# A change to a kernel

A Trainium2 kernel in raw Bass. Each change is traced through the code before it is run; then its result is given, and at the end why.

## The inputs

From the reference program:

~~~python
D_MODEL = 1024
BATCH = 1
SEQ = 512
DEPTH = 1
GLA_HEADS = 4
GLA_DK = 64
GLA_DV = 128
GLA_LOWRANK = 16
GLA_GATE_NORM = 16.0
GLA_CHUNK = 64
SWA_HEADS = 8
SWA_KV_HEADS = 2
SWA_HD = 64
WINDOW = 128
ROPE_THETA = 500000.0
ROPE_DIMS = SWA_HD // 4
N_GROUPS = 4
EXPERTS_PER_GROUP = 8
TOP_K_IN_GROUP = 2
D_EXPERT = 256
EPS = 1e-6
GLA_WIDTH = GLA_HEADS * GLA_DV
SWA_WIDTH = SWA_HEADS * SWA_HD
MIX_WIDTH = GLA_WIDTH + SWA_WIDTH
IN_SIZES = (GLA_HEADS * GLA_DK,
            GLA_HEADS * GLA_DK,
            GLA_WIDTH,
            GLA_WIDTH,
            GLA_LOWRANK,
            SWA_WIDTH,
            SWA_KV_HEADS * SWA_HD,
            SWA_KV_HEADS * SWA_HD)
IN_WIDTH = sum(IN_SIZES)
kernel_name = "hymba_gla_swa_sink_hier_moe_adaln"
_drawn_inputs = setup_inputs
def setup_inputs(seed: int = 0) -> dict:
    key = jax.random.key(seed)
    ks = jax.random.split(key, 24)
    D, L = D_MODEL, DEPTH
    nrm = lambda k, shape, s: jax.random.normal(k, shape, jnp.float32) * s
    return {
        "x": nrm(ks[0], (BATCH, SEQ, D), 1.0),
        "c": nrm(ks[1], (BATCH, D), 1.0),
        "positions": (jnp.arange(SEQ, dtype=jnp.int32)[None, :]
                      + jax.random.randint(ks[2], (BATCH, 1), 0, 1024, dtype=jnp.int32)),
        "ada_w": nrm(ks[3], (L, D, 6 * D), D ** -0.5),
        "ada_b": nrm(ks[4], (L, 6 * D), 0.02),
        "norm_mix_g": 1.0 + nrm(ks[5], (L, D), 0.02),
        "w_in": nrm(ks[6], (L, D, IN_WIDTH), D ** -0.5),
        "gla_w_a2": nrm(ks[7], (L, GLA_LOWRANK, GLA_HEADS * GLA_DK), GLA_LOWRANK ** -0.5),
        "gla_b_a2": nrm(ks[8], (L, GLA_HEADS * GLA_DK), 0.02),
        "gla_norm_g": 1.0 + nrm(ks[9], (L, GLA_HEADS, GLA_DV), 0.02),
        "swa_sinks": nrm(ks[10], (L, SWA_HEADS), 0.5),
        "w_out": nrm(ks[11], (L, MIX_WIDTH, D), MIX_WIDTH ** -0.5),
        "norm_ffn_g": 1.0 + nrm(ks[12], (L, D), 0.02),
        "w_grp": nrm(ks[13], (L, D, N_GROUPS), D ** -0.5),
        "b_grp": nrm(ks[14], (L, N_GROUPS), 0.01),
        "w_exp": nrm(ks[15], (L, D, N_GROUPS * EXPERTS_PER_GROUP), D ** -0.5),
        "b_exp": nrm(ks[16], (L, N_GROUPS * EXPERTS_PER_GROUP), 0.01),
        "w_gate": nrm(ks[17], (L, N_GROUPS, EXPERTS_PER_GROUP, D, D_EXPERT), D ** -0.5),
        "w_up": nrm(ks[18], (L, N_GROUPS, EXPERTS_PER_GROUP, D, D_EXPERT), D ** -0.5),
        "w_down": nrm(ks[19], (L, N_GROUPS, EXPERTS_PER_GROUP, D_EXPERT, D), D_EXPERT ** -0.5),
        "final_norm_g": 1.0 + nrm(ks[20], (D,), 0.02),
    }
def setup_inputs(seed=0):
    import zlib
    import numpy as np
    out = dict(_drawn_inputs(seed))
    spreads = {}
    factors = {'gla_b_a2': 5.789,
     'gla_norm_g': 7.24,
     'swa_sinks': 17.935,
     'b_grp': 20.055,
     'b_exp': 20.404,
     'final_norm_g': 9.08,
     'norm_ffn_g': 4.301}
    for name, (base, spread) in spreads.items():
        noise = np.random.default_rng([zlib.crc32(name.encode()), seed]).standard_normal(out[name].shape)
        drawn = base * np.exp(spread * noise) if base else spread * noise
        out[name] = __import__('jax').numpy.asarray(drawn.astype(out[name].dtype))
    for name, factor in factors.items():
        out[name] = (out[name] * factor).astype(out[name].dtype)
    return out
~~~

## The kernel

This version passes the check below. Parts that the changes do not touch are left out, as marked.

~~~python
from contextlib import ExitStack
import numpy as np
import concourse.bass as bass
from concourse import mybir
P = 128
SEQ, D = 512, 1024
NB = SEQ // P
KD = D // P
GH, DK, DV, RANK = 4, 64, 128, 16
CHUNK = 64
SH, SKV, HD = 8, 2, 64
ROPE = HD // 4
# ... lines 13 to 15 left out
NE = NG * EPG
F = 256
FC = F // P
# ... lines 19 to 24 left out
WIN = CSV + SKV * HD
CHUNKS = [(CA, CA + 512), (CA + 512, WIN), (CQ, CV), (CV, CG), (CG, CA)]
NCH = len(CHUNKS)
PARTS = [1, 0, 2, 4, 3, 5]
PC = 512
NPC = 2 * len(PARTS)
KH = KD // 2
TILE = 64
DEEP = SEQ // TILE - 1
ROWS = SEQ
# ... lines 35 to 42 stand in the diff
AX = mybir.AxisListType.X
def _projected(n, first, second, mods=()):
    last = n + 1 == NB
    return ([first, ("gla_decay", n), ("probs_turn", n), second, *mods, ("gla_operands", n)] +
            ([] if last else [("attn_turn", n + 1)]) + [("attn_value", n), ("gla_scores", n)] +
            ([("gate_scale", 0), ("mix_turn", 0)] if last else [("attn_score", n + 1)]) + [("gla_output", n)] +
# ... lines 49 to 70 left out
def layer_kernel(nc, x, c, positions, ada_w, ada_b, norm_mix_g, w_in, gla_w_a2, gla_b_a2, gla_norm_g,
                 swa_sinks, w_out, norm_ffn_g, w_grp, b_grp, w_exp, b_exp, w_gate, w_up, w_down,
                 final_norm_g, out):
    h_rows = nc.dram_tensor("h_rows", [2 * SEQ, D], F32, kind="Internal").ap()
    y_rows = nc.dram_tensor("y_rows", [2 * SEQ, D], F32, kind="Internal").ap()
    table = nc.dram_tensor("pair_table", [ROWS * NE, 1], I32, kind="Internal").ap()
    with ExitStack() as ctx:
        def sb(name, shape, dt=F32):
            return ctx.enter_context(nc.sbuf_tensor(name, shape, dt))
        def sem(name):
            return ctx.enter_context(nc.semaphore(name))
        CW = [hi - lo for lo, hi in CHUNKS]
        ring = sb("ring", [P, KD * WIN])
# ... lines 84 to 90 left out
        wide = sb("wide", [P, KD * D])
# ... lines 92 to 98 left out
        hreg = sb("hreg", [P, KD * SEQ])
# ... lines 100 to 117 left out
        gkT = shared(2, 2048, 256).rearrange("p (h t) -> p h t", h=2)
        aT = shared(2, 2304, 512).rearrange("p (h t) -> p h t", h=GH)
# ... lines 120 to 128 stand in the diff
        skT = sb("skT", [P, SKV, NB, P])
        lowT = sb("lowT", [32, SEQ])
        wa2 = sb("wa2", [RANK + 1, GH * DK])
        fin_g = amp_f
        gt_fh = gt_f[:, 0:D // 2]
# ... lines 134 to 154 left out
        ps = [ctx.enter_context(nc.psum_tensor(f"ps{i}", [P, 512], F32)) for i in range(8)]
# ... lines 156 to 197 left out
        squares2, mean2, rstd2, h_ready = (
            sem(n) for n in ('squares2', 'mean2', 'rstd2', 'h_ready'))
        h_st0, h_st1, h_st2, h_st3 = (
            sem(n) for n in ('h_st0', 'h_st1', 'h_st2', 'h_st3'))
        h_turned, h_col = (
            sem(n) for n in ('h_turned', 'h_col'))
        logits_ready, logits_read, pairs_marked, places_ready = (
            sem(n) for n in ('logits_ready', 'logits_read', 'pairs_marked', 'places_ready'))
        slot_ready, router_step, router_exps, table_set = (
# ... lines 207 to 218 stand in the diff
            sem(n) for n in ('scat0', 'scat1', 'scat2', 'scat3'))
        e_turned, e_tokens_dve, e_tokens_act, e_gate_up = (
            sem(n) for n in ('e_turned', 'e_tokens_dve', 'e_tokens_act', 'e_gate_up'))
        e_silu, e_act, e_act_turned, e_act_copied = (
# ... lines 223 to 231 stand in the diff
            sem(n) for n in ('y_in3', 'y1_added', 'y2_added', 'y_squared'))
        y_mean, y_rstd, ynorm, out_done = (
# ... lines 234 to 237 left out
        x_v = x.rearrange("a (b p) d -> (a b) p d", p=P)
        out_v = out.rearrange("a (b p) d -> (a b) p d", p=P)
# ... lines 240 to 252 stand in the diff
        scat = [scat0, scat1, scat2, scat3]
        hb = hreg[:, 0:2 * D].rearrange("p (a d) -> p a d", a=2)
        hcT = hreg[:, 2 * D:3 * D].rearrange("p (k t) -> p k t", k=KD)
        rt = hreg[:, 3 * D:4 * D]
        mixT = [ring[:, at_c[0] + i * D:at_c[0] + (i + 1) * D].rearrange("p (k t) -> p k t", k=KD) for i in range(2)]
        sq2t = ring[:, at_c[0] + 2 * D:at_c[0] + 3 * D]
# ... lines 259 to 268 left out
        pair_i = sb("pair_i", [P, 2 * NB], I32)
        halves = sb("halves", [P, 1])
        nths = rt[:, 924:924 + XT]
        depths = rt[:, 940:940 + DEEP]
        extra_i = rt[:, 948:949].bitcast(I32)
        xtile_i = rt[:, 950:950 + 2 * XT].bitcast(I32).rearrange("p (a n) -> p a n", a=2)
# ... lines 275 to 282 stand in the diff
        def take(n):
            EOFF[0] += n
# ... lines 285 to 291 stand in the diff
        xmask = take(XT * NE).rearrange("p (t n) -> p t n", t=XT)
        xdeep = take(DEEP * NE).rearrange("p (n m) -> p n m", n=NE)
        assert EOFF[0] <= NB * WIN
        padt = shared(1, 2048, ROWS * NE // P // 2).bitcast(I32)
        mo_t = shared(0, 3 * D, D)
        y_sb = [[ring[:, (2 * b + r) * D:(2 * b + r + 1) * D] for r in range(2)] for b in range(NB)]
# ... lines 298 to 311 left out
        def _(sp):
# ... lines 313 to 345 left out
            win(4)
            piece(11)
# ... lines 348 to 411 stand in the diff
                        .then_inc(y_in[r][b], 16)
            for b in range(NB):
# ... lines 414 to 419 left out
        def _(pool):
# ... lines 421 to 469 left out
            pool.dma_start(table.rearrange("(p a n) o -> p a (n o)", p=P, a=2),
                           padt.unsqueeze(1).broadcast_to([P, 2, ROWS * NE // P // 2])).then_inc(table_out, 16)
            for st in MIXER_ORDER:
# ... lines 473 to 476 left out
                elif st[0] == "places":
# ... lines 478 to 481 left out
                    for i in (b, NB + b):
                        pool.indirect_dma_start(
                            out=table, out_offset=bass.IndirectOffsetOnAxis(ap=slot_i[:, i:i + 1], axis=0),
                            in_=pair_i[:, i:i + 1], in_offset=None).then_inc(ids_out, 16)
                elif st == ("out_proj", 3, 0):
                    pool.wait_ge(mix_copied, 2 * NB)
                    for i in range(2):
                        pool.memset(hg[i], 0.0).then_inc(hg_init, 1)
                    pool.iota(depths, pattern=[[TILE, DEEP]], base=TILE, channel_multiplier=0, **imp)\
# ... lines 491 to 502 stand in the diff
            last_half = pool.to_reg(4 * SEQ - 1)
            def hold():
                pool.sem_inc(dma_let, 1)
            def gather(from_ids, into, done):
                pool.indirect_dma_start(out=into, out_offset=None, in_=h_rows,
                                        in_offset=bass.IndirectOffsetOnAxis(ap=from_ids, axis=0),
                                        bounds_check=last_row, oob_is_err=False).then_inc(done, 16)
            def scatter(at, src, done):
# ... lines 511 to 563 stand in the diff
        @block.scalar
        def _(act):
# ... lines 566 to 599 left out
            for st in MIXER_ORDER:
                kind = st[0]
                if kind in ("proj", "mod"):
# ... lines 603 to 610 left out
                    else:
                        i = st[1]
                        part, cols = PARTS[i // 2], slice((i % 2) * PC, (i % 2 + 1) * PC)
# ... lines 614 to 616 left out
                        if part == 5:
                            rows = slice((i % 2) * TILE, (i % 2 + 1) * TILE)
                            act.activation(gt_fh[rows, :], ps[bank_of(st)][rows, :], ACT.Copy).then_inc(turn_free, 1)
                        else:
                            act.activation(dst[:, cols], ps[bank_of(st)][:, :], ACT.Copy).then_inc(turn_free, 1)
                elif kind == "low_turn":
                    act.wait_ge(low_turned, 1)
                    act.activation(lowT[0:RANK, :], ps[7][0:RANK, :], ACT.Copy).then_inc(low_ready, 1)
# ... lines 625 to 635 left out
                elif kind == "attn_turn":
# ... lines 637 to 640 left out
                    for kv in range(SKV):
                        for half in range(2):
                            act.activation(skT[half * HD:(half + 1) * HD, kv, n, :], ps[4][kv * HD:(kv + 1) * HD, 0:P],
                                           ACT.Copy).then_inc(attn_copied, 1)
# ... lines 645 to 652 left out
                elif kind == "probs_turn":
                    n = st[1]
                    for i in range(1, 4, 2):
                        act.wait_ge(probs_turned, 4 * n + i + 1)
                        if n == 0:
                            act.activation(probsT[:, 2 * i:2 * i + 2, 1, :],
                                           ps[3 + i][:, :].rearrange("p (h c q) -> p h c q", h=2, c=2)[:, :, 1, :],
                                           ACT.Copy).then_inc(probs_copied, 1)
                        else:
                            act.activation(probsT[:, 2 * i:2 * i + 2, :, :],
                                           ps[3 + i][:, :].rearrange("p (h c q) -> p h c q", h=2, c=2),
                                           ACT.Copy).then_inc(probs_copied, 1)
# ... lines 665 to 687 left out
                elif kind == "gate":
                    b = st[1]
                    act.wait_ge(turn_free, TURN[("proj", 4, b)] + 1)
                    act.activation(proj[:, b, CG:CA], proj[:, b, CG:CA], ACT.Silu).then_inc(gate_ready, 1)
# ... lines 692 to 696 left out
                elif kind == "out_proj":
                    b, i = st[1:]
                    cols = slice(512 * i, 512 * (i + 1))
                    act.wait_ge(x1_done, 2 * b + i + 1)
                    act.activation(sq2t[:, cols], xres[:, b, cols], ACT.Square, scale=D ** -0.5,
# ... lines 702 to 707 stand in the diff
                                       ACT.Copy).then_inc(h_col, 1)
                elif kind == "gla_output":
# ... lines 710 to 713 left out
                    act.activation(osq, ps[2][:, :], ACT.Square).then_inc(gla_squared, 1)
            act.wait_ge(router_step, 1)
# ... lines 716 to 721 stand in the diff
                    .then_inc(e_tokens_act, 1)
            def silu(e, u):
                act.wait_ge(e_gate_up, e + 1)
                act.activation(sg[u % 2], ps[2 + u % 2][0:TILE, 0:F], ACT.Silu).then_inc(e_silu, 1)
            def hidden(e, u):
# ... lines 727 to 756 stand in the diff
                for i in range(2):
                    cols = slice(512 * i, 512 * (i + 1))
                    act.wait_ge(y2_added, 2 * b + i + 1)
                    act.activation(y_sb[b][0][:, cols], xres[:, b, cols], ACT.Square, scale=D ** -0.5,
                                   accum_out=ssq[:, 8 + 4 * i + b:9 + 4 * i + b]).then_inc(y_squared, 1)
        @block.vector
        def _(dve):
            links = [0]
            def link(ins):
                links[0] += 1
                ins.then_inc(chain, 1)
                dve.wait_ge(chain, links[0])
# ... lines 769 to 773 left out
            def piece(i):
# ... lines 775 to 780 left out
                for k in range(KD):
# ... lines 782 to 790 left out
                    else:
                        dve.wait_ge(ada_rows, KD * n + k - 1)
                        dve.scalar_tensor_tensor(out=to, in0=w, scalar=csil[:, k:k + 1], in1=to,
                                                 op0=ALU.mult, op1=ALU.add).then_inc(ada_rows, 1)
                dve.wait_ge(brow_in, 16 * (n + 1))
                dve.wait_ge(ada_rows, KD * n + KD - 1)
                dve.tensor_tensor(a[0:1, :], a[0:1, :], brow, ALU.add).then_inc(bias_added, 1)
                dve.wait_ge(ada_rows, KD * (n + 1))
                dve.wait_ge(bias_added, n + 1)
                dve.tensor_tensor(a, a, acc2, ALU.add).then_inc(acc_ready, 1)
            piece(0)
            dve.wait_ge(ssq_ready, NB)
            dve.tensor_scalar(ssq[:, 0:NB], ssq[:, 0:NB], 1.0 / D, EPS, ALU.mult, ALU.add).then_inc(mean1_ready, 1)
            for half in range(2):
# ... lines 805 to 814 left out
                dve.scalar_tensor_tensor(out=mcol[:, 3, cols], in0=mcol[:, 0, cols], scalar=1.0, in1=mcol[:, 2, cols],
                                         op0=ALU.add, op1=ALU.mult).then_inc(col_vec, 1)
                dve.wait_ge(col_vec, half + 1)
                for k in (4 * half, 4 * half + 2):
                    dve.wait_ge(x_turned, k + 1)
                    dve.tensor_scalar(hT[:, k, :], ps[X_BANK[k]][:, :], mcol[:, 3, k:k + 1], mcol[:, 1, k:k + 1],
                                      ALU.mult, ALU.add).then_inc(h_dve, 1)
# ... lines 822 to 836 left out
            dve.tensor_scalar(ang[:, 1, :], ang[:, 1, :], float(np.pi / 2), None, ALU.add).then_inc(ang_ready, 1)
# ... lines 838 to 850 left out
            for st in MIXER_ORDER:
# ... lines 852 to 946 left out
                elif kind == "gla_scores":
# ... lines 948 to 955 left out
                    for h in range(GH):
                        dve.scalar_tensor_tensor(out=state[CHUNK:P, h, :], in0=state[0:CHUNK, h, :],
                                                 scalar=dec[0:CHUNK, 2 * h:2 * h + 1], in1=kv[0:CHUNK, h, :],
                                                 op0=ALU.mult, op1=ALU.add).then_inc(gla_state, 1)
# ... lines 960 to 971 left out
                elif kind == "out_proj":
# ... lines 973 to 978 left out
                    dve.tensor_tensor(xres[:, b, cols], xres[:, b, cols], t, ALU.add).then_inc(x1_done, 1)
                elif kind == "norm2":
                    b = st[1]
                    dve.wait_ge(squares2, 2 * b + 2)
                    dve.scalar_tensor_tensor(out=ssq[:, 8 + b:9 + b], in0=ssq[:, 8 + b:9 + b], scalar=EPS,
                                             in1=ssq[:, 12 + b:13 + b], op0=ALU.add, op1=ALU.add).then_inc(mean2, 1)
                    dve.wait_ge(rstd2, b + 1)
                    if b >= 2:
                        dve.wait_ge(h_stored[b - 2], 2 * 16)
                        dve.wait_ge(h_turned, 2 * (b - 1))
                    for i in range(2):
                        cols = slice(512 * i, 512 * (i + 1))
                        link(dve.scalar_tensor_tensor(out=hb[:, b % 2, cols], in0=xres[:, b, cols],
                                                      scalar=rstd[:, 8 + b:9 + b], in1=amp_f[:, cols],
                                                      op0=ALU.mult, op1=ALU.mult))
                        dve.tensor_tensor(hb[:, b % 2, cols], hb[:, b % 2, cols], sh_f[:, cols], ALU.add)\
                            .then_inc(h_ready, 1)
                elif kind == "router":
                    b = st[1]
                    dve.wait_ge(logits_ready, b + 1)
                    dve.tensor_tensor(lg[:, b, :], ps[0][:, 0:NR], br[:, :], ALU.add).then_inc(logits_read, 1)
# ... lines 1000 to 1011 left out
                    dve.tensor_tensor(cnt[:, b, :], oh1[:, b, :], oh2[:, b, :], ALU.add).then_inc(pairs_marked, 1)
                elif kind == "places":
# ... lines 1014 to 1019 left out
                    place = rt[:, 40:48].rearrange("p (r b) -> p b r", r=2)[:, b, :]
# ... lines 1021 to 1023 left out
                elif kind == "gla_output":
# ... lines 1025 to 1027 left out
                    for h in range(GH):
                        dve.scalar_tensor_tensor(out=state[0:CHUNK, h, :], in0=state[CHUNK:P, h, :],
                                                 scalar=dec[CHUNK:P, 2 * h + 1:2 * h + 2], in1=kv[CHUNK:P, h, :],
                                                 op0=ALU.mult, op1=ALU.add).then_inc(gla_state, 1)
# ... lines 1032 to 1045 left out
            dve.wait_ge(hg_init, 4)
            link(dve.tensor_tensor(xdeep, ps[2][:, 0:NE].unsqueeze(2).broadcast_to([P, NE, DEEP]),
                                   depths.unsqueeze(1).broadcast_to([P, NE, DEEP]), ALU.is_gt))
            dve.tensor_reduce(more, xdeep, AX, ALU.add).then_inc(router_step, 1)
            dve.wait_ge(router_step, 3)
            link(dve.tensor_tensor_scan(runs, ones[:, 0:NE], more, 0.0, ALU.mult, ALU.add))
            link(dve.tensor_copy(extra_i, runs[:, NE - 1:NE]))
# ... lines 1053 to 1058 stand in the diff
            link(dve.tensor_scalar(xcol[:, 3, :], xcol[:, 2, :], float(TILE * NE), float(TILE * NE),
                                   ALU.mult, ALU.add))
            link(dve.tensor_copy(xtile_i[:, 0, :], xcol[:, 0, :]))
            dve.tensor_copy(xtile_i[:, 1, :], xcol[:, 3, :]).then_inc(extra_ready, 1)
# ... lines 1063 to 1068 left out
            def turn(n, i):
                dve.wait_ge(e_turned, n + 1)
                dve.tensor_copy(heT[i][:, 0:4, :], ps[0][:, :].rearrange("p (k t) -> p k t", k=4))\
                    .then_inc(e_tokens_dve, 1)
# ... lines 1073 to 1111 stand in the diff
                for i in range(2):
                    cols = slice(512 * i, 512 * (i + 1))
                    dve.scalar_tensor_tensor(out=y1[:, cols], in0=y1[:, cols], scalar=topw[:, 0, b:b + 1],
                                             in1=xres[:, b, cols], op0=ALU.mult, op1=ALU.add).then_inc(y1_added, 1)
                for i in range(2):
# ... lines 1117 to 1120 left out
                    dve.scalar_tensor_tensor(out=xres[:, b, cols], in0=y2[:, cols], scalar=topw[:, 1, b:b + 1],
                                             in1=y1[:, cols], op0=ALU.mult, op1=ALU.add).then_inc(y2_added, 1)
            def finish(b):
                dve.wait_ge(y_squared, 2 * b + 2)
                dve.scalar_tensor_tensor(out=ssq[:, 8 + b:9 + b], in0=ssq[:, 8 + b:9 + b], scalar=EPS,
                                         in1=ssq[:, 12 + b:13 + b], op0=ALU.add, op1=ALU.add).then_inc(y_mean, 1)
# ... lines 1127 to 1139 left out
        def _(pe):
# ... lines 1141 to 1180 left out
            for st in MIXER_ORDER:
# ... lines 1182 to 1326 left out
                elif kind == "h_turn":
# ... lines 1328 to 1331 left out
                    for i in range(2):
                        pe.wait_ge(h_ready, 2 * b + i + 1)
# ... lines 1334 to 1336 left out
                        mm.then_inc(h_turned, 1)
# ... lines 1338 to 1352 left out
                elif kind == "places":
# ... lines 1354 to 1359 left out
                    here = ps[place_bank(b)][:, 0:NE]
                    for a in range(b):
                        pe.matmul(here, ones[:, :], cnt[:, a, :], start=a == 0, stop=False)
                    pe.matmul(here, ustrict[:, :], cnt[:, b, :], start=b == 0, stop=True).then_inc(places_ready, 1)
# ... lines 1364 to 1369 left out
            def turn_tile(src, done):
                for i in range(2):
                    for k in range(4 * i, 4 * i + 4):
                        rows = src.rearrange("t (p k) -> t k p", k=KD)[:, k, :]
                        mm = pe.transpose(ps[i][:, (k % 4) * P:(k % 4 + 1) * P], rows, ident[:, :])
                mm.then_inc(done, 1)
            def gate_up(bank, w, hx, done):
                for k in range(KD):
                    pe.matmul(ps[bank][0:TILE, 0:F], hx[:, k, :], wg_sb[w][:, k, :], start=k == 0, stop=k == KD - 1)
                    mm = pe.matmul(ps[bank][TILE:P, 0:F], hx[:, k, :], wu_sb[w][:, k, :], start=k == 0,
                                   stop=k == KD - 1)
                mm.then_inc(done, 1)
            def turn_hidden(bank, a, done):
                for f in range(FC):
                    mm = pe.transpose(ps[bank][:, f * TILE:(f + 1) * TILE], a[:, f * P:(f + 1) * P],
                                      ident[0:TILE, 0:TILE])
                mm.then_inc(done, 1)
            def down_tile(bank, w, a, done):
                for f in range(FC):
                    for i in range(2):
# ... lines 1390 to 1452 stand in the diff
def kernel(**inputs):
    import concourse.bacc as bacc
# ... lines 1455 to 1465 left out
~~~

## The check

Each version is built for the chip and then run in the instruction-level simulator with its race detector on. The run must end, and the outputs must be finite and agree with the reference within bounds. A version can fail by a data race, a semaphore race, a deadlock, NaN or inf, wrong values, a read of memory that it has not written, or a refusal by the build. The simulator fills memory that was never written with NaN and refuses most reads of bytes that still belong to an earlier tile.

## Change 1, to the kernel above

~~~diff
--- before.py
+++ after.py
@@ -35,8 +35,10 @@
 XT = 2 * SEQ // TILE - 1
 PAD = 8192
 BIG = 1.0e30
-SLOTS = 4
-NP = NE // 2
+SLOTS = 5
+OUTS = 4
+NT = NE + 1
+NP = (NT + 1) // 2
 F32, I32, U32 = mybir.dt.float32, mybir.dt.int32, mybir.dt.uint32
 ALU = mybir.AluOpType
 ACT = mybir.ActivationFunctionType
@@ -120,9 +122,9 @@
         state = shared(2, 2816, 512).rearrange("p (h v) -> p h v", h=GH)
         kdec = shared(2, 3328, 256)
         osq = shared(2, 3584, 512)
-        gt_a = sb("gt_a", [P, D])
+        early = sb("early", [P, 2 * D])
+        gt_a, sh_f = early[:, 0:D], early[:, D:2 * D]
         amp_f = sb("amp_f", [P, D])
-        sh_f = sb("sh_f", [P, D])
         gt_f = sb("gt_f", [P, D])
         gla_g = sb("gla_g", [P, GH * DV])
         sqT = sb("sqT", [P, 4, P])
@@ -207,12 +209,12 @@
             sem(n) for n in ('slot_ready', 'router_step', 'router_exps', 'table_set'))
         table_out, ids_out, tab_in, extra_ready = (
             sem(n) for n in ('table_out', 'ids_out', 'tab_in', 'extra_ready'))
-        w_in0, w_in1, w_in2, w_in3 = (
-            sem(n) for n in ('w_in0', 'w_in1', 'w_in2', 'w_in3'))
-        wd_in0, wd_in1, wd_in2, wd_in3 = (
-            sem(n) for n in ('wd_in0', 'wd_in1', 'wd_in2', 'wd_in3'))
-        hg_init, ids_ready, idx_ready, pair_ready = (
-            sem(n) for n in ('hg_init', 'ids_ready', 'idx_ready', 'pair_ready'))
+        w_in0, w_in1, w_in2, w_in3, w_in4 = (
+            sem(n) for n in ('w_in0', 'w_in1', 'w_in2', 'w_in3', 'w_in4'))
+        wd_in0, wd_in1, wd_in2, wd_in3, wd_in4 = (
+            sem(n) for n in ('wd_in0', 'wd_in1', 'wd_in2', 'wd_in3', 'wd_in4'))
+        hg_init, ids_ready, xids_in, xidx_ready = (
+            sem(n) for n in ('hg_init', 'ids_ready', 'xids_in', 'xidx_ready'))
         dma_let, gath0, gath1 = (
             sem(n) for n in ('dma_let', 'gath0', 'gath1'))
         scat0, scat1, scat2, scat3 = (
@@ -223,9 +225,8 @@
             sem(n) for n in ('e_silu', 'e_act', 'e_act_turned', 'e_act_copied'))
         e_down, e_out = (
             sem(n) for n in ('e_down', 'e_out'))
-        ov_ids, ov_idx, ov_free, ov_done = (
-            sem(n) for n in ('ov_ids', 'ov_idx', 'ov_free', 'ov_done'))
-        pe_let = sem('pe_let')
+        ov_free, ov_done, pe_let = (
+            sem(n) for n in ('ov_free', 'ov_done', 'pe_let'))
         fg_in, y_in0, y_in1, y_in2 = (
             sem(n) for n in ('fg_in', 'y_in0', 'y_in1', 'y_in2'))
         y_in3, y1_added, y2_added, y_squared = (
@@ -240,13 +241,15 @@
         gate_v = w_gate.rearrange("l g e (p k) f -> (l g e) p (k f)", k=KD)
         up_v = w_up.rearrange("l g e (p k) f -> (l g e) p (k f)", k=KD)
         down_v = w_down.rearrange("l g e (k p) d -> (l g e) p k d", p=P)
-        SLOT = 2 * KD * F + FC * D
-        slot = [ring[:, i * SLOT:(i + 1) * SLOT] for i in range(3)] + [wide[:, 0:SLOT]]
-        wg_sb = [t[:, 0:KD * F].rearrange("p (k f) -> p k f", k=KD) for t in slot]
-        wu_sb = [t[:, KD * F:2 * KD * F].rearrange("p (k f) -> p k f", k=KD) for t in slot]
-        wd_sb = [t[:, 2 * KD * F:SLOT].rearrange("p (k d) -> p k d", k=FC) for t in slot]
-        w_sem = [w_in0, w_in1, w_in2, w_in3]
-        wd_sem = [wd_in0, wd_in1, wd_in2, wd_in3]
+        PART = KD * F
+        part = [[ring[:, (3 * i + a) * PART:(3 * i + a + 1) * PART] for a in range(3)] for i in range(3)]
+        part += [[wide[:, a * PART:(a + 1) * PART] for a in range(3)]]
+        part += [[hreg[:, 0:PART], early[:, :], wide[:, 3 * PART:4 * PART]]]
+        wg_sb = [t[0].rearrange("p (k f) -> p k f", k=KD) for t in part]
+        wu_sb = [t[1].rearrange("p (k f) -> p k f", k=KD) for t in part]
+        wd_sb = [t[2].rearrange("p (k d) -> p k d", k=FC) for t in part]
+        w_sem = [w_in0, w_in1, w_in2, w_in3, w_in4]
+        wd_sem = [wd_in0, wd_in1, wd_in2, wd_in3, wd_in4]
         h_stored = [h_st0, h_st1, h_st2, h_st3]
         gath = [gath0, gath1]
         y_halves = y_rows.rearrange("r (a d) -> (r a) d", a=2)
@@ -275,8 +278,7 @@
         ids = rt[:, 640:640 + NE].bitcast(I32)
         scat_ids = rt[:, 672:672 + NE].bitcast(I32)
         gath_ids = rt[:, 704:704 + NP].bitcast(I32)
-        now = rt[:, 720:726].bitcast(I32)
-        xids = rt[:, 726:728].bitcast(I32)
+        xids = rt[:, 724:726].bitcast(I32)
         xrun = rt[:, 736:736 + 4 * NE].rearrange("p (a n) -> p a n", a=4)
         xcol = rt[:, 864:864 + 4 * XT].rearrange("p (a n) -> p a n", a=4)
         EOFF = [0]
@@ -285,7 +287,7 @@
             return pflat[:, EOFF[0] - n:EOFF[0]]
         hg = [take(D) for i in range(2)]
         heT = [take(KD * P).rearrange("p (k t) -> p k t", k=KD) for i in range(2)]
-        eo = [take(D // 2) for i in range(SLOTS)]
+        eo = [take(D // 2) for i in range(OUTS)]
         sg = [take(F)[TILE:P, :] for i in range(2)]
         eact = [take(F)[0:TILE, :] for i in range(2)]
         eactT = [take(FC * TILE).rearrange("p (c t) -> p c t", c=FC) for i in range(2)]
@@ -348,64 +350,58 @@
             sp.wait_ge(turn_ready, TURN[("mod", NPC - 1)] + 1)
             sp.dma_start(wout_sb, w_out_v).then_inc(wout_in, 16)
             def gates(e, u):
-                sp.dma_start(slot[u][:, 0:KD * F], gate_v[e]).then_inc(w_sem[u], 16)
-                sp.dma_start(slot[u][:, KD * F:2 * KD * F], up_v[e]).then_inc(w_sem[u], 16)
-            def expert(e, u):
-                gates(e, u)
+                sp.dma_start(part[u][0], gate_v[e]).then_inc(w_sem[u], 16)
+                sp.dma_start(part[u][1], up_v[e]).then_inc(w_sem[u], 16)
+            def downs(e, u):
                 sp.dma_start(wd_sb[u], down_v[e]).then_inc(wd_sem[u], 16)
-            def store_h(b):
-                sp.wait_ge(h_ready, 2 * (b + 1))
-                for r in range(2):
-                    sp.dma_start(h_rows[r * SEQ + b * P:r * SEQ + (b + 1) * P, :], hb[:, b % 2, :])\
-                        .then_inc(h_stored[b], 16)
+            def places_of(e, at, n):
+                with nc.allow_non_contiguous_dma("one id a place"):
+                    for a in range(2):
+                        sp.dma_start(xids[a * TILE:(a + 1) * TILE, 0:1],
+                                     table[bass.ds(at, TILE * NE), :]
+                                     .rearrange("(q e) o -> q (e o)", e=NE)[:, bass.ds(e, 1)]).then_inc(xids_in, 16)
             sp.wait_ge(turn_ready, len(TURN))
-            expert(0, 0)
-            store_h(0)
+            gates(0, 0)
+            downs(0, 0)
             sp.wait_ge(gate_scaled, NB)
-            expert(1, 1)
-            for b in range(1, NB):
-                store_h(b)
+            gates(1, 1)
+            downs(1, 1)
             sp.wait_ge(out_proj_done, 2 * NB)
             sp.wait_ge(squares2, 2 * NB)
             sp.wait_ge(x1_done, 2 * NB)
-            expert(2, 2)
-            sp.wait_ge(ids_out, 16 * 2 * NB)
-            for a in range(2):
-                sp.dma_start(ids[a * TILE:(a + 1) * TILE, :],
-                             table[0:TILE * NE, :].rearrange("(q e) o -> q (e o)", e=NE)).then_inc(tab_in, 16)
-            sp.wait_ge(gath[1], 16)
-            expert(3, 3)
-            def refill(j):
-                for u in range(SLOTS):
-                    e = SLOTS * j + u
-                    sp.wait_ge(e_gate_up, SLOTS * (j - 1) + u + 1)
-                    gates(e, u)
-                    sp.wait_ge(e_down, SLOTS * (j - 1) + u + 1)
-                    sp.dma_start(wd_sb[u], down_v[e]).then_inc(wd_sem[u], 16)
-            with sp.Fori(1, NE // SLOTS) as j:
-                refill(j)
+            for e in range(2, 4):
+                gates(e, e)
+                downs(e, e)
+            sp.wait_ge(h_ready, 2 * NB)
+            sp.wait_ge(h_turned, 2 * NB)
+            for b in range(NB):
+                sp.wait_ge(h_stored[b], 16)
+            gates(4, 4)
+            downs(4, 4)
             sp.wait_ge(extra_ready, 1)
+            first = sp.value_load(xtile_i[0:1, 0, 0:1], min_val=0, max_val=NE - 1)
+            first_at = sp.value_load(xtile_i[0:1, 1, 0:1], min_val=0, max_val=DEEP * TILE * NE)
+            places_of(first, first_at, 0)
+            for n in range(SLOTS, NT):
+                sp.wait_ge(e_gate_up, n - SLOTS + 1)
+                gates(n if n < NE else first, n % SLOTS)
+                sp.wait_ge(e_down, n - SLOTS + 1)
+                downs(n if n < NE else first, n % SLOTS)
             extra = sp.value_load(extra_i[0:1, 0:1], min_val=0, max_val=XT)
-            with sp.If(extra > 0):
-                sp.wait_ge(e_down, NE - SLOTS + 1)
+            with sp.If(extra > 1):
+                sp.wait_ge(e_down, NT)
                 sp.sem_inc(ov_free, 1)
-                with sp.Fori(0, extra) as m:
+                with sp.Fori(1, extra) as m:
                     e = sp.value_load(xtile_i[0:1, 0, bass.ds(m, 1)], min_val=0, max_val=NE - 1)
                     at = sp.value_load(xtile_i[0:1, 1, bass.ds(m, 1)], min_val=0, max_val=DEEP * TILE * NE)
-                    sp.wait_ge(ov_free, m + 1)
-                    sp.dma_start(slot[0][:, 0:KD * F], gate_v[e]).then_inc(w_sem[0], 16)
-                    sp.dma_start(slot[0][:, KD * F:2 * KD * F], up_v[e]).then_inc(w_sem[0], 16)
-                    sp.dma_start(wd_sb[0], down_v[e]).then_inc(wd_sem[0], 16)
-                    with nc.allow_non_contiguous_dma("one id a place"):
-                        for a in range(2):
-                            sp.dma_start(xids[a * TILE:(a + 1) * TILE, 0:1],
-                                         table[bass.ds(at, TILE * NE), :]
-                                         .rearrange("(q e) o -> q (e o)", e=NE)[:, bass.ds(e, 1)])\
-                                .then_inc(ov_ids, 16)
-                sp.wait_ge(ov_free, extra + 1)
+                    sp.wait_ge(ov_free, m + 0)
+                    gates(e, NT % SLOTS)
+                    downs(e, NT % SLOTS)
+                    places_of(e, at, m)
+                sp.wait_ge(ov_free, extra + 0)
                 sp.sem_inc(ov_done, 1)
-            for i in range(4):
-                sp.wait_ge(scat[i], 16 * (NE // 4))
+            for i in range(OUTS):
+                sp.wait_ge(scat[i], 16 * len(range(i, NT, OUTS)))
             for b in range(NB):
                 for r in range(2):
                     sp.dma_start(y_sb[b][r], y_rows[r * SEQ + b * P:r * SEQ + (b + 1) * P, :])\
@@ -491,12 +487,12 @@
                         .then_inc(hg_init, 1)
                     pool.iota(nths, pattern=[[1, XT]], base=0, channel_multiplier=0, **imp).then_inc(hg_init, 1)
             for b in range(NB):
-                pool.wait_ge(h_stored[b], 2 * 16)
+                pool.wait_ge(h_stored[b], 16)
             pool.wait_ge(hg_init, 4)
             pool.wait_ge(tab_in, 2 * 16)
             pairs = ids.rearrange("p (n a) -> p a n", a=2)
             for a in range(2):
-                pool.tensor_copy(gath_ids[a * TILE:(a + 1) * TILE, :], pairs[a * TILE:(a + 1) * TILE, a, :])\
+                pool.tensor_copy(gath_ids[a * TILE:(a + 1) * TILE, 0:NE // 2], pairs[a * TILE:(a + 1) * TILE, a, :])\
                     .then_inc(ids_ready, 1)
             pool.wait_ge(ids_ready, 2)
             last_row = pool.to_reg(2 * SEQ - 1)
@@ -511,53 +507,45 @@
                 pool.indirect_dma_start(out=y_halves, out_offset=bass.IndirectOffsetOnAxis(ap=at, axis=0),
                                         in_=src, in_offset=None, bounds_check=last_half, oob_is_err=False)\
                     .then_inc(done, 16)
-            for i in range(2):
-                gather(gath_ids[:, i:i + 1], hg[i], gath[i])
+            def gather_pair(n):
+                if n >= 2:
+                    pool.wait_ge(e_turned, n - 1)
+                if n < NE // 2:
+                    gather(gath_ids[:, n:n + 1], hg[n % 2], gath[n % 2])
+                else:
+                    pool.wait_ge(xids_in, 2 * 16)
+                    pool.tensor_scalar(xids[:, 1:2], xids[:, 0:1], 2.0, halves[:, 0:1], ALU.mult, ALU.add)\
+                        .then_inc(xidx_ready, 1)
+                    gather(xids[0:TILE, 0:1], hg[n % 2][0:TILE, :], gath[n % 2])
+            for n in range(2):
+                gather_pair(n)
             pool.tensor_scalar(scat_ids, ids, 2.0, halves[:, 0:1], ALU.mult, ALU.add).then_inc(ids_ready, 1)
+            gather_pair(2)
             pool.wait_ge(ids_ready, 3)
-            def pair_ahead(n, i):
-                there = n if isinstance(n, int) else pool.snap(n + 0)
-                pool.wait_ge(e_turned, n - 1)
-                pool.tensor_copy(now[:, 4 + i:5 + i], gath_ids[:, bass.ds(there, 1)]).then_inc(idx_ready, 1)
-                pool.wait_ge(idx_ready, n - 1)
-                hold()
-                gather(now[:, 4 + i:5 + i], hg[i], gath[i])
-            def give(e, u, j, first):
-                here = e if isinstance(e, int) else pool.snap(e + 0)
-                if not first:
-                    pool.wait_ge(scat[u], 16 * j)
-                    hold()
-                pool.tensor_copy(now[:, u:u + 1], scat_ids[:, bass.ds(here, 1)]).then_inc(pair_ready, 1)
-                pool.wait_ge(pair_ready, e + 1)
-                pool.wait_ge(e_out, e + 1)
-                hold()
-                scatter(now[:, u:u + 1], eo[u], scat[u])
-            def group(j, first=False, last=False):
-                for u in range(SLOTS):
-                    if u % 2 == 0 and not last:
-                        pair_ahead(2 * j + 2 + u // 2, u // 2)
-                    give(SLOTS * j + u, u, j, first)
-            group(0, first=True)
-            with pool.Fori(1, NE // SLOTS - 1) as j:
-                group(j)
-            group(NE // SLOTS - 1, last=True)
+            for n in range(NT):
+                if n % 2 == 0 and n // 2 + 3 < NP:
+                    gather_pair(n // 2 + 3)
+                if n == NE:
+                    pool.wait_ge(xidx_ready, 1)
+                pool.wait_ge(e_out, n + 1)
+                scatter(scat_ids[:, n:n + 1] if n < NE else xids[:, 1:2], eo[n % OUTS], scat[n % OUTS])
             pool.wait_ge(extra_ready, 1)
             extra = pool.value_load(extra_i[0:1, 0:1], min_val=0, max_val=XT)
-            with pool.If(extra > 0):
-                for i in range(4):
-                    pool.wait_ge(scat[i], 16 * (NE // 4))
-                with pool.Fori(0, extra) as m:
-                    pool.wait_ge(ov_ids, (m + 1) * 32)
+            with pool.If(extra > 1):
+                for i in range(OUTS):
+                    pool.wait_ge(scat[i], 16 * len(range(i, NT, OUTS)))
+                with pool.Fori(1, extra) as m:
+                    pool.wait_ge(xids_in, (m + 1) * 32)
                     hold()
                     pool.tensor_scalar(xids[:, 1:2], xids[:, 0:1], 2.0, halves[:, 0:1], ALU.mult, ALU.add)\
-                        .then_inc(ov_idx, 1)
-                    pool.wait_ge(ov_idx, m + 1)
+                        .then_inc(xidx_ready, 1)
+                    pool.wait_ge(xidx_ready, m + 1)
                     hold()
-                    gather(xids[0:TILE, 0:1], hg[0][0:TILE, :], gath[0])
-                    pool.wait_ge(e_out, m + NE + 1)
+                    gather(xids[0:TILE, 0:1], hg[NP % 2][0:TILE, :], gath[NP % 2])
+                    pool.wait_ge(e_out, m + NT)
                     hold()
-                    scatter(xids[:, 1:2], eo[0], scat[0])
-                    pool.wait_ge(scat[0], (m + NE // SLOTS + 1) * 16)
+                    scatter(xids[:, 1:2], eo[NT % OUTS], scat[NT % OUTS])
+                    pool.wait_ge(scat[NT % OUTS], (m + len(range(NT % OUTS, NT, OUTS))) * 16)
                     pool.sem_inc(ov_free, 1)
             for b in range(NB):
                 power(8 + b, 1, y_mean, b + 1, y_rstd)
@@ -702,6 +690,9 @@
                                    accum_out=ssq[:, 8 + 4 * i + b:9 + 4 * i + b]).then_inc(squares2, 1)
                 elif kind == "h_turn":
                     b = st[1]
+                    act.wait_ge(h_ready, 2 * (b + 1))
+                    act.dma_start(h_rows.rearrange("(r t) d -> t r d", r=2)[b * P:(b + 1) * P, :, :],
+                                  hb[:, b % 2, :].unsqueeze(1).broadcast_to([P, 2, D])).then_inc(h_stored[b], 16)
                     for i in range(2):
                         act.wait_ge(h_turned, 2 * b + i + 1)
                         act.activation(hcT[:, 4 * i:4 * i + 4, :], ps[i][:, :].rearrange("p (k t) -> p k t", k=4),
@@ -716,6 +707,10 @@
             act.activation(rt[:, 0:16], rt[:, 0:16], ACT.Exp).then_inc(router_exps, 1)
             act.wait_ge(router_step, 2)
             act.activation(rt[:, 32:36], rt[:, 32:36], ACT.Exp).then_inc(router_exps, 1)
+            act.wait_ge(ids_out, 16 * 2 * NB)
+            for a in range(2):
+                act.dma_start(ids[a * TILE:(a + 1) * TILE, :],
+                              table[0:TILE * NE, :].rearrange("(q e) o -> q (e o)", e=NE)).then_inc(tab_in, 16)
             def turn(n, i):
                 act.wait_ge(e_turned, n + 1)
                 act.activation(heT[i][:, 4:8, :], ps[1][:, :].rearrange("p (k t) -> p k t", k=4), ACT.Copy)\
@@ -727,30 +722,19 @@
                 act.wait_ge(e_act_turned, e + 1)
                 act.activation(eactT[u % 2], ps[6 + u % 2][:, 0:FC * TILE].rearrange("p (c t) -> p c t", c=FC),
                                ACT.Copy).then_inc(e_act_copied, 1)
-            def group(j, last=False):
-                for u in range(SLOTS):
-                    e = SLOTS * j + u
-                    silu(e, u)
-                    if u % 2 and not (last and u == SLOTS - 1):
-                        turn(2 * j + (u + 1) // 2, (u + 1) // 2 % 2)
-                    hidden(e, u)
             turn(0, 0)
-            group(0)
-            with act.Fori(1, NE // SLOTS - 1) as j:
-                group(j)
-            group(NE // SLOTS - 1, last=True)
+            for n in range(NT):
+                silu(n, n)
+                if n % 2 and (n + 1) // 2 < NP:
+                    turn((n + 1) // 2, (n + 1) // 2 % 2)
+                hidden(n, n)
             act.wait_ge(extra_ready, 1)
             extra = act.value_load(extra_i[0:1, 0:1], min_val=0, max_val=XT)
-            with act.If(extra > 0):
-                with act.Fori(0, extra) as m:
-                    act.wait_ge(e_turned, m + NP + 1)
-                    act.activation(heT[0][:, 4:8, 0:TILE], ps[1][:, :].rearrange("p (k t) -> p k t", k=4)[:, :, 0:TILE],
-                                   ACT.Copy).then_inc(e_tokens_act, 1)
-                    act.wait_ge(e_gate_up, m + NE + 1)
-                    act.activation(sg[0], ps[2][0:TILE, 0:F], ACT.Silu).then_inc(e_silu, 1)
-                    act.wait_ge(e_act_turned, m + NE + 1)
-                    act.activation(eactT[0], ps[6][:, 0:FC * TILE].rearrange("p (c t) -> p c t", c=FC), ACT.Copy)\
-                        .then_inc(e_act_copied, 1)
+            with act.If(extra > 1):
+                with act.Fori(1, extra) as m:
+                    turn(m + NP - 1, NP % 2)
+                    silu(m + NT - 1, NT)
+                    hidden(m + NT - 1, NT)
             act.wait_ge(h_ready, 2 * NB)
             act.dma_start(fin_g[:, :], final_norm_g.unsqueeze(0).broadcast_to([P, D])).then_inc(fg_in, 16)
             for b in range(NB):
@@ -1053,6 +1037,7 @@
             link(dve.tensor_tensor(xmask, runs.unsqueeze(1).broadcast_to([P, XT, NE]),
                                    nths.unsqueeze(2).broadcast_to([P, XT, NE]), ALU.is_le))
             link(dve.tensor_reduce(xcol[:, 0, :], xmask, AX, ALU.add))
+            link(dve.tensor_scalar(xcol[:, 0, :], xcol[:, 0, :], float(NE - 1), None, ALU.min))
             link(dve.tensor_tensor(xmask, xmask, more.unsqueeze(1).broadcast_to([P, XT, NE]), ALU.mult))
             link(dve.tensor_reduce(xcol[:, 1, :], xmask, AX, ALU.add))
             link(dve.tensor_tensor(xcol[:, 2, :], nths, xcol[:, 1, :], ALU.subtract))
@@ -1073,39 +1058,26 @@
             def product(e, u):
                 dve.wait_ge(e_silu, e + 1)
                 dve.tensor_tensor(eact[u % 2], sg[u % 2], ps[2 + u % 2][TILE:P, 0:F], ALU.mult).then_inc(e_act, 1)
-            def give(e, u, j, first):
-                dve.wait_ge(e_down, e + 1)
-                if not first:
-                    dve.wait_ge(scat[u], 16 * j)
-                dve.tensor_tensor(eo[u], ps[4 + u % 2][:, :], gt_fh, ALU.mult).then_inc(e_out, 1)
-            def group(j, first=False, last=False):
-                for u in range(SLOTS):
-                    e = SLOTS * j + u
-                    product(e, u)
-                    if u % 2 and not (last and u == SLOTS - 1):
-                        turn(2 * j + (u + 1) // 2, (u + 1) // 2 % 2)
-                    if u:
-                        give(e - 1, u - 1, j, first)
-                    elif not first:
-                        give(e - 1, SLOTS - 1, j - 1, isinstance(j, int) and j == 1)
+            def give(n, i, used):
+                dve.wait_ge(e_down, n + 1)
+                if used:
+                    dve.wait_ge(scat[i], 16 * used)
+                dve.tensor_tensor(eo[i], ps[4 + n % 2][:, :], gt_fh, ALU.mult).then_inc(e_out, 1)
             turn(0, 0)
-            group(0, first=True)
-            group(1)
-            with dve.Fori(2, NE // SLOTS - 1) as j:
-                group(j)
-            group(NE // SLOTS - 1, last=True)
-            give(NE - 1, SLOTS - 1, NE // SLOTS - 1, False)
+            for n in range(NT):
+                product(n, n)
+                if n % 2 and (n + 1) // 2 < NP:
+                    turn((n + 1) // 2, (n + 1) // 2 % 2)
+                if n:
+                    give(n - 1, (n - 1) % OUTS, (n - 1) // OUTS)
+            give(NE, NE % OUTS, NE // OUTS)
             extra = dve.value_load(extra_i[0:1, 0:1], min_val=0, max_val=XT)
-            with dve.If(extra > 0):
-                with dve.Fori(0, extra) as m:
-                    dve.wait_ge(e_turned, m + NP + 1)
-                    dve.tensor_copy(heT[0][:, 0:4, 0:TILE],
-                                    ps[0][:, :].rearrange("p (k t) -> p k t", k=4)[:, :, 0:TILE])\
-                        .then_inc(e_tokens_dve, 1)
-                    dve.wait_ge(e_silu, m + NE + 1)
-                    dve.tensor_tensor(eact[0], sg[0], ps[2][TILE:P, 0:F], ALU.mult).then_inc(e_act, 1)
-                    dve.wait_ge(e_down, m + NE + 1)
-                    dve.tensor_tensor(eo[0], ps[4][:, :], gt_fh, ALU.mult).then_inc(e_out, 1)
+            with dve.If(extra > 1):
+                with dve.Fori(1, extra) as m:
+                    turn(m + NP - 1, NP % 2)
+                    product(m + NT - 1, NT)
+                    dve.wait_ge(e_down, m + NT)
+                    dve.tensor_tensor(eo[NT % OUTS], ps[4 + NT % 2][:, :], gt_fh, ALU.mult).then_inc(e_out, 1)
             def add_experts(b):
                 y1, y2 = y_sb[b]
                 dve.wait_ge(y_in[0][b], 16)
@@ -1390,63 +1362,50 @@
                         mm = pe.matmul(ps[bank][i * TILE:(i + 1) * TILE, :], a[:, f, :],
                                        wd_sb[w][:, f, 512 * i:512 * (i + 1)], start=f == 0, stop=f == FC - 1)
                 mm.then_inc(done, 1)
-            def turn(n, i, j):
-                pe.wait_ge(gath[i], 16 * (j + 1))
+            def turn(n, i, landed):
+                pe.wait_ge(gath[i], 16 * landed)
                 turn_tile(hg[i], e_turned)
-            def down(e, u, j, first):
-                pe.wait_ge(e_act_copied, e + 1)
-                pe.wait_ge(wd_sem[u], 16 * (j + 1))
-                if not (first and u < 2):
-                    pe.wait_ge(e_out, e - 1)
-                down_tile(4 + u % 2, u, eactT[u % 2], e_down)
-            def hidden(e, u):
-                pe.wait_ge(e_act, e + 1)
-                pe.sem_inc(pe_let, 1)
-                turn_hidden(6 + u % 2, eact[u % 2], e_act_turned)
-            def group(j, first=False, last=False):
-                for u in range(SLOTS):
-                    e = SLOTS * j + u
-                    if u % 2 == 0:
-                        pe.wait_ge(e_tokens_act, 2 * j + u // 2 + 1)
-                        pe.wait_ge(e_tokens_dve, 2 * j + u // 2 + 1)
-                    pe.wait_ge(w_sem[u], 32 * (j + 1))
-                    if not (first and u < 2):
-                        pe.wait_ge(e_act, e - 1)
-                    gate_up(2 + u % 2, u, heT[u // 2][:, :, (u % 2) * TILE:(u % 2 + 1) * TILE], e_gate_up)
-                    if u == 1:
-                        turn(2 * j + 1, 1, j)
-                    elif u == 3 and not last:
-                        turn(2 * j + 2, 0, j + 1)
-                    if u:
-                        down(e - 1, u - 1, j, first)
-                    elif not first:
-                        down(e - 1, SLOTS - 1, j - 1, False)
-                    hidden(e, u)
+            def down(n):
+                pe.wait_ge(e_act_copied, n + 1)
+                pe.wait_ge(wd_sem[n % SLOTS], 16 * (n // SLOTS + 1))
+                if n >= 2:
+                    pe.wait_ge(e_out, n - 1)
+                down_tile(4 + n % 2, n % SLOTS, eactT[n % 2], e_down)
             pe.wait_ge(slot_ready, NB)
             pe.wait_ge(router_step, 3)
-            turn(0, 0, 0)
-            group(0, first=True)
-            with pe.Fori(1, NE // SLOTS - 1) as j:
-                group(j)
-            group(NE // SLOTS - 1, last=True)
-            down(NE - 1, SLOTS - 1, NE // SLOTS - 1, False)
+            turn(0, 0, 1)
+            for n in range(NT):
+                if n % 2 == 0:
+                    pe.wait_ge(e_tokens_act, n // 2 + 1)
+                    pe.wait_ge(e_tokens_dve, n // 2 + 1)
+                pe.wait_ge(w_sem[n % SLOTS], 32 * (n // SLOTS + 1))
+                if n >= 2:
+                    pe.wait_ge(e_act, n - 1)
+                gate_up(2 + n % 2, n % SLOTS, heT[n // 2 % 2][:, :, (n % 2) * TILE:(n % 2 + 1) * TILE], e_gate_up)
+                if n % 2 and (n + 1) // 2 < NP:
+                    turn((n + 1) // 2, (n + 1) // 2 % 2, (n + 1) // 4 + 1)
+                if n:
+                    down(n - 1)
+                pe.wait_ge(e_act, n + 1)
+                turn_hidden(6 + n % 2, eact[n % 2], e_act_turned)
+            down(NE)
             pe.wait_ge(extra_ready, 1)
             extra = pe.value_load(extra_i[0:1, 0:1], min_val=0, max_val=XT)
-            with pe.If(extra > 0):
-                pe.wait_ge(e_out, NE)
-                with pe.Fori(0, extra) as m:
-                    pe.wait_ge(gath[0], (m + NP // 2 + 1) * 16)
-                    turn_tile(hg[0], e_turned)
-                    pe.wait_ge(e_tokens_act, m + NP + 1)
-                    pe.wait_ge(e_tokens_dve, m + NP + 1)
-                    pe.wait_ge(w_sem[0], (m + NE // SLOTS + 1) * 32)
-                    gate_up(2, 0, heT[0][:, :, 0:TILE], e_gate_up)
-                    pe.wait_ge(e_act, m + NE + 1)
+            with pe.If(extra > 1):
+                pe.wait_ge(e_out, NT)
+                s, i = NT % SLOTS, NT % 2
+                with pe.Fori(1, extra) as m:
+                    turn(NP, NP % 2, m + len(range(NP % 2, NP, 2)))
+                    pe.wait_ge(e_tokens_act, m + NP)
+                    pe.wait_ge(e_tokens_dve, m + NP)
+                    pe.wait_ge(w_sem[s], (m + len(range(s, NT, SLOTS))) * 32)
+                    gate_up(2 + i, s, heT[NP % 2][:, :, 0:TILE], e_gate_up)
+                    pe.wait_ge(e_act, m + NT)
                     pe.sem_inc(pe_let, 1)
-                    turn_hidden(6, eact[0], e_act_turned)
-                    pe.wait_ge(e_act_copied, m + NE + 1)
-                    pe.wait_ge(wd_sem[0], (m + NE // SLOTS + 1) * 16)
-                    down_tile(4, 0, eactT[0], e_down)
+                    turn_hidden(6 + i, eact[i], e_act_turned)
+                    pe.wait_ge(e_act_copied, m + NT)
+                    pe.wait_ge(wd_sem[s], (m + len(range(s, NT, SLOTS))) * 16)
+                    down_tile(4 + i, s, eactT[i], e_down)
 _INS = ["x", "c", "positions", "ada_w", "ada_b", "norm_mix_g", "w_in", "gla_w_a2", "gla_b_a2", "gla_norm_g",
         "swa_sinks", "w_out", "norm_ffn_g", "w_grp", "b_grp", "w_exp", "b_exp", "w_gate", "w_up", "w_down",
         "final_norm_g"]
~~~

### Trace

1. Hunks in order.
   - Constants: `SLOTS` 5, `OUTS` 4, `NT` = 33, `NP` = 17.
   - `early` [P, 2048] joins `gt_a` and `sh_f`.
   - Semaphores: `w_in4`, `wd_in4`, `xids_in`, `xidx_ready` added; `ov_ids`, `ov_idx`, `idx_ready`, `pair_ready` removed.
   - Weight views: five slots of three parts. The fifth lies in `hreg`, `early` and the end of `wide`.
   - `now` is removed and `xids` moves to `rt[:, 724:726]`. `eo` keeps 4 buffers.
   - SP: `store_h` and the `ids` loads removed, `places_of` added, expert loop unrolled to 33 tiles, overflow loop from 1.
   - Pool: `h_stored` wait 16, `gather_pair`, unrolled scatters, overflow from 1.
   - ACT: one broadcast store of `hb` per block in `h_turn`, `ids` loads, unrolled loops.
   - DVE: a min on `xcol[:, 0, :]`, unrolled expert loop.
   - PE: unrolled expert loop, overflow on slot 3 and odd banks.

2. Space. `early` has the bytes of the two tensors it replaces. `PART` = 8·256 = 2048. Slot 3 takes `wide` 0 to 6144, and slot 4's third part takes 6144 to 8192, exactly `KD * D`. `hreg[:, 0:2048]` is exactly `hb`, so `hcT` and `rt` stay clear. `gath_ids` ends at 721, below 724, and `xids` ends at 726, below 736.

3. Does `gates(4, 4)` overwrite live data? `sh_f` is last read by the adds that increment `h_ready`, and SP waits for 8. `hb` is also read by the transposes (`h_turned` 8) and by the stores (`h_stored[b]` 16 for every b). `gt_a` belongs to the mixer gate; its readers are left out, while SP has waited for `x1_done` 8. The printed waits cover the slot.

4. Tile counts. Tile n uses slot n % 5. At n = 5, SP waits for `e_gate_up` 1 before refilling slot 0, and PE expects `w_sem[0]` 64. At n = 32, slot 2 has had fills for 2, 7, ..., 32, seven of them, and PE waits for 32·(32//5 + 1) = 224. Both match.

5. Gathers. Pair 16 uses `gath[0]`, whose pairs 0, 2, ..., 16 make nine landings. `(n + 1) // 4 + 1` at n = 31 is 9. The first overflow gather uses `gath[1]`: eight earlier landings plus m = 1 gives 9, and PE waits for `m + 8` = 9. Pool issues `gather_pair(16)` at n = 26 after `e_turned` 15. PE reaches that in tile 27 before `down(26)`, and this needs no later scatter, so no cycle arises there.

6. Scatters. `give(n - 1, ...)` waits for `scat[i]` at 16·((n-1)//4), which is the scatter four tiles earlier. At the end, `scat[0]` gets 9 increments and the others 8, as `len(range(i, NT, OUTS))` says. An overflow trip at m = 1 writes `eo[1]` and waits for `scat[1]` at 16·9. The final `ov_free` count is 1 + (extra - 1) = extra, as SP waits.

7. The always-run tile 32 when nothing overflows: `runs` is zero everywhere, so the masked count is 32 and the new min makes it 31, inside `max_val=NE - 1`. `first_at` is 64·32. The empty places should hold the filler `PAD` = 8192. That exceeds `last_row` 1023, and 2·8192 exceeds `last_half` 2047, so both are skipped. `hg[0]` keeps earlier finite rows.

8. Does `places_of(first, first_at, 0)` read `table` after the id scatters landed? SP formerly had `sp.wait_ge(ids_out, 16 * 2 * NB)` ahead of every table read. That wait now stands on ACT only, before the `ids` loads. SP now has `extra_ready` as its nearest wait. DVE gives that after a chain of router operations whose printed waits are `hg_init` and `router_step`; none is on `ids_out`. The scatters are DMAs, and the Trainium skill says a DMA that reads what another DMA wrote must wait for that DMA's completion semaphore. Lines 1032 to 1045 are left out and might hold an order, so this is a possible race on the read of `table`.

9. The h store. SP used to issue two DMAs per block, each `.then_inc(h_stored[b], 16)`, reaching 32. ACT now issues one DMA with two broadcast copies, `.then_inc(h_stored[b], 16)`, reaching 16. Its source may repeat, and its destination names each row once. Every reader of this semaphore must therefore ask for at most 16.

10. Readers of `h_stored`:
    - SP: `sp.wait_ge(h_stored[b], 16)`, reachable.
    - Pool: `pool.wait_ge(h_stored[b], 16)`, changed from `2 * 16`, reachable.
    - DVE, in `norm2`: `if b >= 2: dve.wait_ge(h_stored[b - 2], 2 * 16)`. The DVE hunks of the diff begin at old lines 1053 and 1073. This line lies before them, in the `norm2` branch, and no hunk touches it. It still asks for 32.

11. Trips of `norm2` by hand. For b = 0 and b = 1 the wait is skipped and `h_ready` reaches 4. ACT's `h_turn` for block 0 waits for `h_ready` 2 and stores, so `h_stored[0]` ends at 16. For b = 2 DVE waits for `h_stored[0]` at 32. Could anything else supply the other 16? The only other source was `store_h`, removed from SP. The old count of exactly 32 was already its two DMAs, and the remaining printed ACT code issues one store a block. The value stays at 16.

12. Consequences. DVE never issues the `hb` writes of block 2, so `h_ready` stops at 4. ACT's `h_turn` for block 2 waits for `h_ready` 6, and SP waits for `h_ready` 8. PE waits in `h_turn` for `h_ready` 5. Pool cannot pass `h_stored[2]`. DVE also never reaches `extra_ready`, so the table read of step 8 is never issued.

13. Weighing. The unmet wait `dve.wait_ge(h_stored[b - 2], 2 * 16)` is certain on every schedule, and it is met in the mixer before any expert work. The possible race on `table` lies behind it and cannot be reached. The expert counts, the slot layout and the tile-32 handling hold up. The forecast is that the kernel stops with DVE waiting for ever at block 2 of `norm2`.

Verdict before the run: it deadlocks (chance of passing: 3 in 100).

### Result

The version deadlocked.

~~~text
DeadlockException: Deadlock detected!
simulate(): machine quiescent with 7 timeline(s) still parked — deadlock:
  The program has branches, so an instruction said to be still to come may never run.
  Core 0: DVE is stuck at I-1990 (EventSemaphore, just before kernel.py:975): h_st0 (Sem183) is 16 and must be >= 32. Everything found on this core that adds to it has run; ACT I-999 (DMACopy, kernel.py:694) is the last in program order.
  Core 0: SP is stuck at I-142 (EventSemaphore, just before kernel.py:353): out_proj_done (Sem177) is 7 and must be >= 8. PE I-3260 (Matmult, kernel.py:1296) would add 1, but comes 17 instructions after I-3241, where PE is stuck.
  Core 0: PE is stuck at I-3241 (EventSemaphore, just before kernel.py:1307): logits_read (Sem190) is 1 and must be >= 2. DVE I-1998 (TensorTensor, kernel.py:983) would add 1, but comes 5 instructions after I-1990, where DVE is stuck; 2 more instructions would add to it.
  Core 0: PL is stuck at I-522 (EventSemaphore, just before kernel.py:479): slot_ready (Sem193) is 0 and must be >= 1. DVE I-2037 (TensorCopy, kernel.py:1006) would add 1, but comes 25 instructions after I-1990, where DVE is stuck; 3 more instructions would add to it.
  Core 0: ACT is stuck at I-1017 (Activation, kernel.py:689): x1_done (Sem178) is 6 and must be >= 7. DVE I-2042 (TensorTensor, kernel.py:963) would add 1, but comes 28 instructions after I-1990, where DVE is stuck; 1 more instruction would add to it.
~~~

## Trying a fix

Steps 10 and 11 found it: the DVE message's `h_st0` 16 against 32 is the stale `2 * 16` wait in `norm2`. The other four printed stalls follow from it. Step 8's missing `ids_out` wait on SP is mended too.

~~~diff
--- before.py
+++ after.py
@@ -382,4 +382,5 @@
             first = sp.value_load(xtile_i[0:1, 0, 0:1], min_val=0, max_val=NE - 1)
             first_at = sp.value_load(xtile_i[0:1, 1, 0:1], min_val=0, max_val=DEEP * TILE * NE)
+            sp.wait_ge(ids_out, 16 * 2 * NB)
             places_of(first, first_at, 0)
             for n in range(SLOTS, NT):
@@ -969,5 +970,5 @@
                     dve.wait_ge(rstd2, b + 1)
                     if b >= 2:
-                        dve.wait_ge(h_stored[b - 2], 2 * 16)
+                        dve.wait_ge(h_stored[b - 2], 16)
                         dve.wait_ge(h_turned, 2 * (b - 1))
                     for i in range(2):
~~~

One broadcast store per block brings each `h_stored[b]` to 16, the full count that DVE now asks for before it reuses `hb`. The eight id scatters bring `ids_out` to 128, which ACT already awaits, so the added SP wait is reachable and needs no expert tile. The remaining risk is the unrolled expert section, which has never run: slot 4's overwrites, tile 32 and the left-out readers. Its printed counts agree, so a pass is likelier than not. Chance of passing: 80 in 100.

The patched version passed the check.

The run confirms that the patched version runs to its end within bounds; it was not run on a chip. The `norm2` line cures the deadlock and keeps the single broadcast store. The SP wait makes the order before `places_of` explicit, but no run tested it alone, and left-out lines may already give that order. It gives up any overlap of this first id read with unfinished id scatters. No further place to mend shows in the printed lines.

## Why change 1 failed

The deciding rule is arithmetic from the code: a wait cannot ask for more than the sum of its increments. Before the change, the two DMAs of `store_h` supplied the whole 32.

The lowered count still protects `hb[:, b % 2, :]`, because the Trainium skill's DMA page says the full 16 means that all of a DMA's data landed. A chip would hang too, since nothing supplies the other 16.

The trace in hindsight. The forecast of the trace was right. Steps 9 to 11 decided it.

Step 12 does not hold in "PE waits in `h_turn` for `h_ready` 5": PE is parked earlier, on `logits_read`. The waits that it lists for ACT, SP and Pool are not reached either: those engines stop on `x1_done`, `out_proj_done` and `slot_ready`.

Step 8 rested partly on left-out lines. The failing run stopped before that table read, so it does not settle the doubt. The patched version has `sp.wait_ge(ids_out, 16 * 2 * NB)` there and so lacks the gap; the version without that wait but with the `norm2` repair was not run. Step 3 left the readers of `gt_a` open.

To carry over. When a change merges several DMAs into one or moves them to another engine, total the increments of their semaphore again and compare every wait on it, on every engine, including branches that the diff leaves alone. When a wait moves with one read to another engine, check the reads that stay behind.
